# A change to a kernel

A Trainium2 kernel in raw Bass. Each change is traced through the code before it is run; then its result is given, and at the end why.

## The inputs

From the reference program:

~~~python
D_MODEL = 2048
BATCH = 1
SEQ = 512
DEPTH = 1
GLA_HEADS = 4
GLA_KEY_WIDTH = D_MODEL // 2
GLA_VAL_WIDTH = D_MODEL
GLA_DK = GLA_KEY_WIDTH // GLA_HEADS
GLA_DV = GLA_VAL_WIDTH // GLA_HEADS
GLA_GATE_RANK = 16
GLA_GATE_NORMALIZER = 16.0
GLA_CHUNK = 64
CONV_CHANNELS = D_MODEL
CONV_KERNEL = 31
PEER_HEADS = 8
PEER_N_KEYS = 128
PEER_N_EXPERTS = PEER_N_KEYS * PEER_N_KEYS
PEER_DKEY = 256
PEER_HALF = PEER_DKEY // 2
PEER_TOPK = 16
PEER_TOKEN_BLOCK = 128
EPS = 1e-6
IN_SIZES = (GLA_KEY_WIDTH, GLA_KEY_WIDTH, GLA_VAL_WIDTH, GLA_VAL_WIDTH,
            GLA_GATE_RANK, GLA_GATE_RANK, 2 * CONV_CHANNELS, D_MODEL, D_MODEL)
IN_WIDTH = 2 * GLA_KEY_WIDTH + 2 * GLA_VAL_WIDTH + 2 * GLA_GATE_RANK + 2 * CONV_CHANNELS + 2 * D_MODEL
kernel_name = "hybrid_gla_conformer_peer_encoder"
_drawn_inputs = setup_inputs
def setup_inputs(seed: int = 0) -> dict:
    key = jax.random.key(seed)
    ks = jax.random.split(key, 24)
    L, D = DEPTH, D_MODEL
    def nrm(k, shape, scale):
        return jax.random.normal(k, shape, jnp.float32) * scale
    return {
        "x": nrm(ks[0], (BATCH, SEQ, D), 1.0),
        "norm1_g": 1.0 + nrm(ks[1], (L, D), 0.02),
        "w_in": nrm(ks[2], (L, D, IN_WIDTH), D ** -0.5),
        "gla_gk_fwd_w": nrm(ks[3], (L, GLA_GATE_RANK, GLA_KEY_WIDTH), GLA_GATE_RANK ** -0.5),
        "gla_gk_fwd_b": nrm(ks[4], (L, GLA_KEY_WIDTH), 0.1),
        "gla_gk_bwd_w": nrm(ks[5], (L, GLA_GATE_RANK, GLA_KEY_WIDTH), GLA_GATE_RANK ** -0.5),
        "gla_gk_bwd_b": nrm(ks[6], (L, GLA_KEY_WIDTH), 0.1),
        "gla_onorm_g": 1.0 + nrm(ks[7], (L, GLA_HEADS, GLA_DV), 0.02),
        "gla_w_o": nrm(ks[8], (L, GLA_VAL_WIDTH, D), GLA_VAL_WIDTH ** -0.5),
        "conv_w": nrm(ks[9], (L, CONV_KERNEL, CONV_CHANNELS), CONV_KERNEL ** -0.5),
        "conv_b": nrm(ks[10], (L, CONV_CHANNELS), 0.01),
        "conv_ln_g": 1.0 + nrm(ks[11], (L, CONV_CHANNELS), 0.02),
        "conv_ln_b": nrm(ks[12], (L, CONV_CHANNELS), 0.01),
        "conv_w_pw2": nrm(ks[13], (L, CONV_CHANNELS, D), CONV_CHANNELS ** -0.5),
        "w_out": nrm(ks[14], (L, D, D), D ** -0.5),
        "norm2_g": 1.0 + nrm(ks[15], (L, D), 0.02),
        "peer_w_q": nrm(ks[16], (L, D, PEER_HEADS * PEER_DKEY), D ** -0.5),
        "peer_keys": nrm(ks[17], (L, PEER_HEADS, 2, PEER_N_KEYS, PEER_HALF), PEER_HALF ** -0.5),
        "peer_u": nrm(ks[18], (L, PEER_N_EXPERTS, D), D ** -0.5),
        "peer_v": nrm(ks[19], (L, PEER_N_EXPERTS, D), PEER_HEADS ** -0.5),
        "final_norm_g": 1.0 + nrm(ks[20], (D,), 0.02),
    }
def setup_inputs(seed=0):
    import zlib
    import numpy as np
    out = dict(_drawn_inputs(seed))
    spreads = {}
    factors = {'gla_gk_fwd_b': 3.084,
     'gla_gk_bwd_b': 3.06,
     'gla_onorm_g': 46.358,
     'conv_b': 4.042,
     'conv_ln_g': 40.974,
     'conv_ln_b': 80.518,
     'final_norm_g': 23.715,
     'norm2_g': 15.858}
    for name, (base, spread) in spreads.items():
        noise = np.random.default_rng([zlib.crc32(name.encode()), seed]).standard_normal(out[name].shape)
        drawn = base * np.exp(spread * noise) if base else spread * noise
        out[name] = __import__('jax').numpy.asarray(drawn.astype(out[name].dtype))
    for name, factor in factors.items():
        out[name] = (out[name] * factor).astype(out[name].dtype)
    return out
~~~

## The kernel

This version passes the check below. Parts that the changes do not touch are left out, as marked.

~~~python
import concourse.bass as bass
from concourse import mybir
from contextlib import ExitStack
import numpy as np
P = 128
F32 = mybir.dt.float32
U32 = mybir.dt.uint32
I32 = mybir.dt.int32
ALU = mybir.AluOpType
ACT = mybir.ActivationFunctionType
AX = mybir.AxisListType
D = 2048
T = 512
KT = D // P
# ... lines 15 to 23 left out
PH = 8
NK = 128
TOP = 16
# ... lines 27 to 34 left out
T1 = T - P
# ... lines 36 to 39 left out
TN = T1 - PAD
# ... lines 41 to 52 left out
SB_MA1 = SB_OG1 + 32
SB_MA1_LAST = SB_MA1 + 36
SB_GB1 = SB_MA1_LAST + 8
SB_PW1 = SB_GB1 + 16
SB_OUT1 = SB_PW1 + 16
SB_WQ1 = SB_OUT1 + 16
SB_MA2 = SB_WQ1 + 2 * PH
SB_MB2 = SB_MA2 + 32
SB_OUT2 = SB_MB2 + 32
SB_WQ2 = SB_OUT2 + 16
# ... lines 63 to 69 stand in the diff
IT_AT = (2, 5)
X1_AT = 80
GB_AT = 79
XC_AT, SQUARE_AT = 84, 85
RSTD_AT, ROOT_AT, RECIP_AT = 89, 89, 90
SCALE1_AT, SILU1_AT = 91, 91
PW_AT = 95
SCALE2_AT, SILU2_AT = 96, 97
RES1_AT = (103, 105, 107, 109)
# ... lines 79 to 91 stand in the diff
GATE_OUT_AT = 12
SCORES_AT = 13
SUMS_AT, ROOTS_AT, SCALE_AT = 9, 12, 14
QUERY_FROM, QUERY_STEP = 4, 4
class Chain:
    def __init__(self, eng, sem):
        self.eng, self.sem, self.n = eng, sem, 0
    def enter(self):
        self.start = self.n
    def leave(self):
        self.wait()
        self.eng.sem_inc(self.sem, self.start - self.n)
# ... lines 104 to 112 left out
def hold(eng, sem, value, passed):
    eng.wait_ge(sem, value)
    eng.sem_inc(passed, 1)
def hybrid_block(nc, x, x_t, col_rows, w_in, w_v, w_ga, w_gb, w_gk, gk_f_w, gk_b_w, onorm_g, w_o, w_oq, w_pw2, w_pwq, w_out, norm2_g, w_q,
# ... lines 117 to 120 left out
    with ctx:
        def sb(name, shape, dt=F32):
            return ctx.enter_context(nc.sbuf_tensor(name, shape, dt))
        def sem(name):
            return ctx.enter_context(nc.semaphore(name))
        def view(t, off, *shape):
            n = 1
            for s in shape:
                n *= s
            a = t[:, off:off + n]
            if len(shape) == 2:
                a = a.rearrange("p (a b) -> p a b", b=shape[1])
            elif len(shape) == 3:
                a = a.rearrange("p (a b c) -> p a b c", b=shape[1], c=shape[2])
            return a
        arena_h = sb("arena_h", [P, KT * T])
# ... lines 137 to 154 stand in the diff
        x2 = view(arena_o, 0, KT, T)
        cv = view(arena_c, 0, KT, T)
        h2 = view(arena_c, 0, KT, T)
        sq_x = view(arena_c, 0, KT, T)
        rstd_x = view(arena_c, SG, T)
        wgk = view(arena_c, SG + T, KT, 32 + RANK)
        o_ = [0]
        def take(*shape):
            n = 1
# ... lines 164 to 187 left out
        gbc_o = take(D)
        gkw = take(DK)
        glow = take(T)
        assert o_[0] <= SG, o_[0]
        sig0 = view(arena_c, RU, 2, 2, GL)
        upad0 = view(arena_c, RU + 600, 2, P + 2 * PAD)
        sigm0 = view(arena_c, RU + 1024, 2, 512)
        tmp0 = view(arena_c, RU + 4096, 512)
        mg0 = view(arena_c, RU + 6144, 4, 512)
        rstd0 = view(arena_c, RU + 1792, P)
        root0 = view(arena_c, RU + 1920, P)
        mgT0 = view(arena_c, RU + 2048, KT, P)
        sq0 = view(arena_c, RU + 4096, KT, P)
        junk0 = view(arena_c, RU + 6144, KT, P)
        s_0 = cv[:, :, P:2 * P].rearrange("p (c h) n -> p c h n", h=PH)
        u_keep = gate_all[:, 16:31, :].rearrange("p u k -> p (u k)").rearrange("p (t r) -> p t r", r=PAD)
        u_next = idx_all[:, 16:31, :].rearrange("p u k -> p (u k)").rearrange("p (t r) -> p t r", r=PAD).bitcast(F32)
        upad1 = view(arena_c, SG, 2, T1 + 2 * PAD)
        sig1 = view(arena_c, SG + 828, 2, T1)
        sigm1 = view(arena_c, SG + 1596, 2, P)
        sqr1 = view(arena_c, SG, 2, T1)
        rstd1 = view(arena_c, SG + 768, T1)
        tmp1 = view(arena_c, SG + 1200, 2, P)
        sgb1 = view(arena_c, MG, KT, P)
        mgT1 = hT[:, :, 0:P]
        qh1 = view(arena_c, SG + 1596, 2, P)
        s_1 = view(arena_c, MG, 2, PH, NK)
        sigm2 = view(arena_c, SG + 1200, 2, T2)
        mgT2 = hT[:, :, 0:T2]
        h2T2 = view(arena_h, 2 * D, KT, T2)
        gbc2_2 = view(arena_h, D, D)
        junk2 = view(arena_h, 0, KT, P)
# ... lines 220 to 230 stand in the diff
        def topk_work(at, n, **more):
            w, o = {}, at
            for name, shape, kind in (
                    ("vals", (2 * n, TOP), F32), ("s_rep0", (NK,), F32), ("s_rep1", (NK,), F32),
                    ("best", (n, TOP), F32),
                    ("pa", (n, TOP), F32), ("pb", (n, TOP), F32), ("ia", (n, TOP), F32), ("ib", (n, TOP), F32),
                    ("idxf", (2 * n, TOP), F32), ("ee", (n, TOP), F32), ("es", (n,), F32),
                    ("idx_u", (2 * n, TOP), U32), ("pos_u", (n, TOP), U32), ("pos_a", (n, TOP), U32),
                    ("pos_b", (n, TOP), U32)):
                w[name] = view(arena_c, o, *shape)
                if kind == U32:
                    w[name] = w[name].bitcast(U32)
# ... lines 243 to 246 left out
        work_00, end = topk_work(MG + 1280, 1, cand=view(arena_c, MG + 768, TOP * TOP),
                                 cand2=view(arena_c, MG + 1024, TOP * TOP),
                                 onehot=view(arena_c, MG + 1792, 1, TOP, TOP))
        assert end <= MG + 1792
        REST = PH - 1
        def spare(t, off, *shape):
            n = int(np.prod(shape))
            a = cv[:, 8 + t, 2 * P + off:2 * P + off + n]
            return a.rearrange("p (a b) -> p a b", b=shape[1]) if len(shape) == 2 else a
        half = REST * TOP
        work_0 = dict(vals=spare(0, 0, 2 * REST, TOP), s_rep=(spare(1, 0, NK), spare(1, NK, NK)),
# ... lines 258 to 260 left out
                      idx_u=spare(6, 0, 2 * REST, TOP).bitcast(U32), pos_u=spare(7, 0, REST, TOP).bitcast(U32),
                      pos_a=spare(7, half, REST, TOP).bitcast(U32),
                      pos_b=view(arena_c, MG + 256, REST, TOP).bitcast(U32),
                      cand=work_00["cand"], cand2=work_00["cand2"],
                      onehot=cv[:, 0:REST, 2 * P:4 * P].rearrange("p h (a b) -> p h a b", b=TOP))
        work_1, end = topk_work(SG, 1, cand=view(arena_c, SG + 600, TOP * TOP),
                                cand2=view(arena_c, SG + 856, TOP * TOP),
                                onehot=view(arena_c, SG + 856, 1, TOP, TOP))
        assert end <= SG + 600
        work_2, end = topk_work(SG, NB2, cand=view(arena_c, MG + 512, TOP * TOP),
                                cand2=view(arena_c, MG + 768, TOP * TOP),
# ... lines 272 to 285 stand in the diff
        act_g2 = view(arena_h, 2 * D + 544, 2, TOP)
        act_w2 = view(arena_h, 2 * D + 576, 2, TOP)
        gbc_f = view(arena_h, 3 * D, D)
        sq_f = view(arena_c, MG + 2048, KT, P)
        y_last = view(arena_h, 0, D)
        ps = [ctx.enter_context(nc.psum_tensor(f"bank{n}", [P, 512], F32)) for n in range(8)]
        const_step = sem("const_step")
        consts = sem("consts")
        x_in = [sem(f"x_in{b}") for b in range(NB)]
# ... lines 295 to 347 left out
        ln0, ln1 = ({what: sem(f"ln{n}_{what}")
                     for what in ("sum", "xc", "sq", "ms", "root", "scaled", "act")}
                    for n in range(2))
        ln0["added"] = sem("ln0_added")
# ... lines 352 to 362 left out
        n2_h = sem("n2_h")
        n2_tr = sem("n2_tr")
        n2_ev = sem("n2_ev")
        keys_in = sem("keys_in")
        pq_mm = sem("pq_mm")
        pq_ev = sem("pq_ev")
        s_mm = sem("s_mm")
        s_ev = sem("s_ev")
        sm_in = sem("sm_in")
# ... lines 372 to 378 stand in the diff
        w_ready = sem("w_ready")
        diag1_ready = sem("diag1_ready")
        mix1_free = sem("mix1_free")
        idx2_ready = sem("idx2_ready")
        uv_ready = [sem(f"uv_ready{s}") for s in range(SLOTS)]
        dotted2 = sem("dotted2")
        uv_used = sem("uv_used")
        act2_done = sem("act2_done")
        diag_ready = sem("diag_ready")
# ... lines 388 to 407 left out
        def _(sp):
# ... lines 409 to 463 left out
            for half in range(2):
                part = slice(half * (D // 2), (half + 1) * (D // 2))
                sp.wait_ge(fin_y, NB + half)
                sp.dma_start(out_d[NB - 1][:, part], y_last[:, part]).then_inc(out_done, 16)
            sp.wait_ge(out_done, 16 * (NB + 1))
        @block.gpsimd
        def _(pool):
            G = nc.gpsimd
            G.memset(ident[:], 0.0).then_inc(const_step, 1)
# ... lines 473 to 479 stand in the diff
                            pattern=[[1, P]], channel_multiplier=-1).then_inc(consts, 1)
            G.memset(reset, 1.0).then_inc(const_step, 1)
            pool.wait_ge(const_step, 3)
            G.memset(reset.rearrange("p (c t) -> p c t", t=P)[:, :, 0:1], 0.0).then_inc(consts, 1)
            G.iota(iota_i[:], pattern=[[1, TOP]], base=0, channel_multiplier=0).then_inc(const_step, 1)
            pool.wait_ge(const_step, 4)
            G.tensor_copy(iota16[:], iota_i[:]).then_inc(consts, 1)
            for U in range(2 * PH):
                pool.wait_ge(idx_ready, U + 1)
# ... lines 489 to 500 stand in the diff
                with pool.Fori(0, PH // 2) as i:
                    for m in range(2):
                        hold(pool, idx_sem, i * 2 + (idx_first + m + 1), pool_passed)
                        for k in range(TOP):
                            n = m * TOP + k
                            at = bass.IndirectOffsetOnAxis(ap=idx[:, m, k:k + 1], axis=0)
                            hold(pool, uv_used, i * 2 * TOP + (first + n + 1), pool_passed)
                            s = n % SLOTS
                            pool.indirect_dma_start(out=uv_row[s], out_offset=None, in_=uv_tab, in_offset=at)\
                                .then_inc(uv_ready[s], 16)
            pair_gathers(idx_ready, idx_cur, 2 * PH, 0)
            pair_gathers(idx2_ready, idx_cur2, 0, PH * TOP)
        @block.scalar
        def _(act):
# ... lines 515 to 517 left out
            for c in range(4):
                act.wait_ge(x_in[c], 16)
                A(sq_x[:, 4 * c:4 * c + 2, :], hT[:, 4 * c:4 * c + 2, :], ACT.Square).then_inc(n1_sq, 1)
            act.wait_ge(n1_ms, 1)
            A(rstd_x, rstd_x, ACT.Sqrt).then_inc(n1_root, 1)
            act.dma_start(gbc_o, onorm_g.rearrange("a h e -> a (h e)").broadcast_to([P, D])).then_inc(gbc_in, 16)
# ... lines 524 to 580 left out
            act.dma_start(gbc2, norm2_g.broadcast_to([P, D])).then_inc(gbc_in, 16)
# ... lines 582 to 592 left out
            for g in range(4):
                act.wait_ge(ln0["xc"], g + 1)
                A(sq0[:, 4 * g:4 * g + 4, :], cv[:, 4 * g:4 * g + 4, 0:P], ACT.Square).then_inc(ln0["sq"], 1)
            group_gate0(0)
            act.wait_ge(ln0["ms"], 1)
            A(root0, rstd0, ACT.Sqrt).then_inc(ln0["root"], 1)
            def ln_out(ln, t, lo, hi):
                A(cv[:, t, lo:hi], cv[:, t, lo:hi], ACT.Silu, bias=cols[:, t, R_LB:R_LB + 1],
                  scale=cols[:, t, R_LG:R_LG + 1]).then_inc(ln["act"], 1)
            for t in range(KT):
                act.wait_ge(ln0["scaled"], t // 4 + 1)
                ln_out(ln0, t, 0, P)
# ... lines 605 to 641 left out
            def expert(U, k, dots=dotted, ahead=0):
                one = slice(k, k + 1)
                act.wait_ge(dots, U * TOP + (k + 1 + ahead))
                A(act_g[:, one], act_u[:, one], ACT.Gelu).then_inc(act_done, 1)
                act.wait_ge(act_done, U * TOP + (k + 1))
                A(act_w[:, one], act_g[:, one], ACT.Copy, scale=gate_all[:, bass.ds(U, 1), k]).then_inc(w_ready, 1)
            for h in range(PH):
# ... lines 649 to 652 left out
                for n, head in EARLY.items():
# ... lines 654 to 662 left out
            def first_taps(j):
                act.wait_ge(pair["glu1"]["use"], 2 * j + 4)
                for m in range(2):
                    t = 2 * j + m
                    A(cv[:, t, P:T], upad1[:, m, 0:T1], ACT.Identity, bias=cols[:, t, R_CB:R_CB + 1],
                      scale=cols[:, t, R_CW:R_CW + 1]).then_inc(tap1, 1)
            def og1_silu(j, s):
                for m in range(2):
                    act.wait_ge(og1["mm"], 4 * j + 2 * s + m + 1)
                    bank = ps[4 + 2 * s + m][:, 0:T1]
# ... lines 673 to 687 left out
            def beside(s):
                for j in range(8):
                    r = s - TURN_AT[j]
# ... lines 691 to 703 left out
                if 0 <= s - SQUARE_AT < 4:
                    for t in range(4 * (s - SQUARE_AT), 4 * (s - SQUARE_AT) + 4):
# ... lines 706 to 708 left out
                        A(sqr1[:, t % 2, :], cv[:, t, P:T], ACT.Square).then_inc(ln1["sq"], 1)
# ... lines 710 to 722 left out
                if s == PW_AT + 9:
                    act.wait_ge(pair["mb1"]["use"], 2 + 8)
                    act.dma_start(gbc2, norm2_g.broadcast_to([P, D])).then_inc(gbc_in, 16)
# ... lines 726 to 745 left out
                if s == NORM2_AT:
                    act.wait_ge(out2["free"], 4 + 8)
                    act.dma_start(gbc2_2, norm2_g.broadcast_to([P, D])).then_inc(gbc_in, 16)
# ... lines 749 to 751 left out
                if s == NORM2_AT + 1:
                    norm2_root(2)
                    norm2_root(3)
                if NORM2_AT + 3 <= s < NORM2_AT + 5:
                    norm2_out(s - NORM2_AT - 1)
                if s == QUERY2_AT:
                    queries_out(2 * PH, 0, NB2, qh2)
                    scores_out(2 * PH, 0, NB2, lambda c: s_2[:, c])
                if s == STEPS - TOP + SCORES_AT:
                    queries_out(2 * PH + 1, 0, NB2, qh2)
                    act.wait_ge(s_free, 2 * PH + 1)
                    scores_out(2 * PH + 1, 0, NB2, lambda c: s_2[:, c])
            for s in range(len(EARLY) - 1, STEPS):
                if s >= len(EARLY):
                    expert(s // TOP, s % TOP)
# ... lines 767 to 773 stand in the diff
                for k in range(TOP):
                    expert(U, k, dotted2, -STEPS)
                    act.wait_ge(w_ready, U * TOP + (k + 1))
                    act.wait_ge(uv_used, U * TOP + (k + 1 - STEPS))
                    A(diag1[:, k % SLOTS, :], ident[:], ACT.Copy, scale=act_w[:, k:k + 1]).then_inc(diag1_ready, 1)
                    after(k)
            with act.Fori(2 * PH, 3 * PH - 2) as U:
                def head_beside(k):
                    if k == EXP_AT:
# ... lines 783 to 799 left out
            def two_units(i, after):
                for n in range(2 * TOP):
# ... lines 802 to 806 left out
                    A(act_w2[:, m, one], act_g2[:, m, one], ACT.Copy,
                      scale=gate_all[:, bass.ds(i * 2 + (SIDE + m), 1), k]).then_inc(act2_done, 1)
                    act.wait_ge(act2_done, i * 4 * TOP + (2 * n + 2))
                    act.wait_ge(uv_used, i * 2 * TOP + (PH * TOP + n + 1))
                    A(diag[:, n % SLOTS, :], ident[:], ACT.Copy, scale=act_w2[:, m, one]).then_inc(diag_ready, 1)
# ... lines 812 to 820 left out
            def gains_load():
                act.wait_ge(mix1_free, PH + 1)
                act.dma_start(gbc_f, final_g.rearrange("(a d) -> a d", a=1).broadcast_to([P, D])).then_inc(gbc_in, 16)
# ... lines 824 to 831 left out
        def _(dve):
            V = nc.vector
            chain = Chain(dve, dve_chain)
            def mean_square(dst, src, n):
                return V.tensor_scalar(small[:, dst:dst + 1], small[:, src:src + 1], 1.0 / n, EPS, ALU.mult, ALU.add)
            def inverse(dst, src):
                return V.reciprocal(small[:, dst:dst + 1], small[:, src:src + 1])
            for p in pair.values():
                dve.sem_inc(p["use"], 2)
            dve.sem_inc(og1["used"], 4)
# ... lines 842 to 848 stand in the diff
                dve.wait_ge(x_in[c], 16)
                chain.step(V.tensor_tensor(mine, hT[:, 4 * c + 2:4 * c + 4, :], hT[:, 4 * c + 2:4 * c + 4, :], ALU.mult))
                dve.wait_ge(n1_sq, c + 1)
                V.tensor_tensor(sq_x[:, 4 * c:4 * c + 2, :], sq_x[:, 4 * c:4 * c + 2, :], mine, ALU.add)\
                    .then_inc(n1_sum, 1)
            dve.wait_ge(n1_mm, 1)
            V.tensor_scalar(rstd_x, ps[0][:], EPS, None, ALU.add).then_inc(n1_ms, 1)
            dve.wait_ge(n1_root, 1)
            chain.step(V.reciprocal(rstd_x, rstd_x))
# ... lines 858 to 861 left out
            dve.wait_ge(consts, 5)
            dve.wait_ge(gbc_in, 16)
            with dve.Fori(0, HEADS) as h:
# ... lines 865 to 899 left out
                def merge_scores(c):
# ... lines 901 to 905 left out
                    V.copy_predicated(p_t[:, c % 2, :], causal.bitcast(U32), bank[:, 0:P]).then_inc(sc_done, 1)
# ... lines 907 to 934 left out
            with dve.Fori(0, KT // 4) as i:
                chain.enter()
                for m in range(2):
# ... lines 938 to 944 left out
                    for r in range(TAPS):
                        for t in range(2):
                            tile = i * 4 + (2 * m + t)
                            dst = cv[:, bass.ds(tile, 1), 0:P].rearrange("p a t -> p (a t)")
# ... lines 949 to 966 left out
            def add_tiles(first):
                chain.step(V.tensor_tensor(sq0[:, 0:8, :], first[:, 0:8], first[:, 8:16], ALU.add))
                chain.step(V.tensor_tensor(sq0[:, 0:4, :], sq0[:, 0:4, :], sq0[:, 4:8, :], ALU.add))
                chain.step(V.tensor_tensor(sq0[:, 0:2, :], sq0[:, 0:2, :], sq0[:, 2:4, :], ALU.add))
                V.tensor_tensor(sq0[:, 0, :], sq0[:, 0, :], sq0[:, 1, :], ALU.add).then_inc(ln0["added"], 1)
# ... lines 972 to 981 left out
            add_tiles(cv[:, :, 0:P])
            for n in range(8):
                og0_scale(n)
            dve.wait_ge(ln0["sum"], 1)
            for g in range(4):
                dst = cv[:, 4 * g:4 * g + 4, 0:P]
                V.tensor_tensor(dst, dst, ps[0][:, 0:P].unsqueeze(1).broadcast_to([P, 4, P]), ALU.subtract)\
                    .then_inc(ln0["xc"], 1)
            dve.wait_ge(ln0["sq"], 4)
            add_tiles(sq0)
            merge0(0)
            dve.wait_ge(ln0["sum"], 2)
            V.tensor_scalar(rstd0, ps[1][:, 0:P], EPS, None, ALU.add).then_inc(ln0["ms"], 1)
            dve.wait_ge(ln0["root"], 1)
            V.reciprocal(rstd0, root0).then_inc(ln0["ms"], 1)
            dve.wait_ge(ln0["ms"], 2)
            for g in range(4):
                dst = cv[:, 4 * g:4 * g + 4, 0:P]
                V.tensor_tensor(dst, dst, rstd0.unsqueeze(1).broadcast_to([P, 4, P]), ALU.mult)\
                    .then_inc(ln0["scaled"], 1)
# ... lines 1002 to 1009 left out
            def norm2_mean(b):
                dve.wait_ge(n2_sum, b + 1)
                mean_square(36 + b, 32 + b, D).then_inc(n2_ms, 1)
            def norm2(b, gain):
                dve.wait_ge(n2_root, b + 1)
                chain.step(inverse(44 + b, 40 + b))
                V.scalar_tensor_tensor(block_of(h2, b), block_of(x2, b), small[:, 44 + b:45 + b],
                                       gain, ALU.mult, ALU.mult).then_inc(n2_h, 1)
# ... lines 1018 to 1036 left out
            def topk_parts(first, count, nb, scores, w, place_in):
# ... lines 1038 to 1072 left out
                def softmax():
# ... lines 1074 to 1076 left out
                    chain.step(V.tensor_tensor(place_in(gate_all), ee,
# ... lines 1078 to 1098 left out
                    if k == GATE_OUT_AT:
                        softmax()
                return after
            def dot(n):
                there, value = landed(n)
                dve.wait_ge(there, value)
                row = by_tile(slot_of(n)[:, 0:D])
                V.scalar_tensor_tensor(row, row, 1.0, block_of(h2, n // P), ALU.mult, ALU.mult,
                                       accum_out=act_u[:, n % TOP:n % TOP + 1]).then_inc(dotted, 1)
# ... lines 1108 to 1114 stand in the diff
                p = pair["glu1"]
                if j:
                    dve.wait_ge(cv1_done, 2 * j)
                chain.mark(V.tensor_copy(upad1[:, :, 0:PAD], u_keep[:, 2 * j:2 * j + 2, :]))
                chain.step(V.tensor_copy(upad1[:, :, PAD:2 * PAD], u_next[:, 2 * j:2 * j + 2, :]))
                for m in range(2):
                    dve.wait_ge(p["val"], 2 * j + m + 1)
                    dve.wait_ge(p["sig"], 2 * j + m + 1)
                    V.tensor_tensor(upad1[:, m, 2 * PAD:PAD + T1], ps[2 + m][:, 0:TN], sig1[:, m, 0:TN], ALU.mult)\
                        .then_inc(p["use"], 1)
                dve.wait_ge(p["use"], 2 * j + 4)
            def conv1(j, first, end):
                for n in range(first, end):
                    r, m = n // 2, n % 2
                    dst = cv[:, 2 * j + m, P:T]
# ... lines 1130 to 1134 left out
                    ins = V.scalar_tensor_tensor(dst, upad1[:, m, r:r + T1], tap, dst, ALU.mult, ALU.add)
# ... lines 1136 to 1140 left out
            def og1_scale(j, s):
                for m in range(2):
                    t = 4 * j + 2 * s + m
                    dve.wait_ge(og1["sig"], t + 1)
                    V.tensor_tensor(oT[:, t, P:T], ps[4 + 2 * s + m][:, 0:T1], oT[:, t, P:T], ALU.mult)\
# ... lines 1146 to 1175 left out
            def beside(s):
                for j in range(8):
                    r, steps = s - TURN_AT[j], TURN_AT[j + 1] - TURN_AT[j]
# ... lines 1179 to 1184 left out
                if 0 <= s - XC_AT < 4:
                    dve.wait_ge(ln1["sum"], 1)
                    dve.wait_ge(cv1_done, KT)
                    mean = ps[0][:, 0:T1].unsqueeze(1).broadcast_to([P, 2, T1])
                    for g in range(2 * (s - XC_AT), 2 * (s - XC_AT) + 2):
                        dst = cv[:, 2 * g:2 * g + 2, P:T]
                        V.tensor_tensor(dst, dst, mean, ALU.subtract).then_inc(ln1["xc"], 1)
                if s == RSTD_AT:
                    dve.wait_ge(ln1["sq_used"], KT)
                    V.tensor_scalar(rstd1, ps[1][:, 0:T1], EPS, None, ALU.add).then_inc(ln1["ms"], 1)
# ... lines 1195 to 1197 left out
                if 0 <= s - SCALE1_AT < 2:
                    dve.wait_ge(ln1["ms"], 2)
                    for g in range(2 * (s - SCALE1_AT), 2 * (s - SCALE1_AT) + 2):
                        dst = cv[:, 4 * g:4 * g + 4, P:2 * P]
                        V.tensor_tensor(dst, dst, rstd1[:, 0:P].unsqueeze(1).broadcast_to([P, 4, P]), ALU.mult)\
                            .then_inc(ln1["scaled"], 1)
                if 0 <= s - SCALE2_AT < 4:
                    for g in range(2 * (s - SCALE2_AT), 2 * (s - SCALE2_AT) + 2):
                        dst = cv[:, 2 * g:2 * g + 2, 2 * P:T]
                        V.tensor_tensor(dst, dst, rstd1[:, P:T1].unsqueeze(1).broadcast_to([P, 2, T2]), ALU.mult)\
# ... lines 1208 to 1239 left out
            def indices(U):
                V.tensor_copy(idx_cur[:, U % 2, :], idx_all[:, U, :]).then_inc(idx_ready, 1)
# ... lines 1242 to 1246 left out
            for h in range(1, PH):
                find[2 * h - 2]()
                find[2 * h - 1]()
                for n, head in EARLY.items():
# ... lines 1251 to 1256 left out
            chain.step(V.memset(upad1[:, :, PAD + T1:], 0.0))
            for U in range(2 * PH):
# ... lines 1259 to 1262 left out
                for k in range(TOP):
                    s = U * TOP + k
                    if s in EARLY:
                        continue
                    dot(s)
                    takes = s in TURN_AT[:8]
                    if takes:
                        glu1_take(TURN_AT.index(s))
# ... lines 1271 to 1276 left out
                    if s < SUMS_FROM and not takes:
# ... lines 1278 to 1283 left out
            def close(U, b=2):
                dve.wait_ge(uv_used, U * TOP + (TOP + SLOTS - STEPS))
                add_sums(b, 4, mix1_free)
                dve.wait_ge(mix1_free, U + (2 - 2 * PH))
            def unit(U, b, after, closes=2):
                for k in range(TOP):
                    s = k % SLOTS
                    dve.wait_ge(uv_ready[s], (U - 2 * PH) * (16 * TOP // SLOTS) + (HAD + 16 * (k // SLOTS + 1)))
                    row = by_tile(uv_row[s][:, 0:D])
                    V.scalar_tensor_tensor(row, row, 1.0, block_of(h2, b), ALU.mult, ALU.mult,
                                           accum_out=act_u[:, k:k + 1]).then_inc(dotted2, 1)
# ... lines 1295 to 1297 left out
                    if k == COPY_AT:
                        nxt = U + 1
                        V.tensor_copy(idx_cur[:, bass.ds(nxt % 2, 1), :], idx_all[:, bass.ds(nxt, 1), :])\
# ... lines 1301 to 1310 left out
            def final_means(blocks):
                for b in blocks:
                    dve.wait_ge(fin_sum, b + 1)
                    mean_square(52 + b, 48 + b, D).then_inc(fin_ms, 1)
# ... lines 1315 to 1320 left out
            def two_units(b, lu, after, first=False):
                for n in range(2 * TOP):
                    m, k = n // TOP, n % TOP
                    s = n % SLOTS
                    dve.wait_ge(uv_ready[s], (lu + PH) * (16 * TOP // SLOTS) + (HAD + 16 * (n // SLOTS + 1)))
                    row = by_tile(uv_row[s][:, 0:D])
                    V.scalar_tensor_tensor(row, row, 1.0, block_of(h2, b), ALU.mult, ALU.mult,
                                           accum_out=act_u2[:, m, k:k + 1]).then_inc(dotted2, 1)
                    if k == TOP // 2:
                        dve.wait_ge(uv_used, lu * TOP + (PH * TOP + m * TOP + SLOTS))
                        V.tensor_copy(idx_cur2[:, 1 - m:2 - m, :], idx_all[:, bass.ds(lu + (SIDE + m + 1), 1), :])\
                            .then_inc(idx2_ready, 1)
                    if n == LAST_CLOSE_AT:
                        if first:
                            close(SIDE - 1)
                        else:
                            dve.wait_ge(uv_used, lu * TOP + (PH * TOP + SLOTS))
                            add_sums(b, 4, mix_free)
                            dve.wait_ge(mix_free, lu + 2)
                    if n == TOP + LAST_CLOSE_AT:
                        dve.wait_ge(uv_used, lu * TOP + (PH * TOP + TOP + SLOTS))
# ... lines 1342 to 1356 left out
            dve.wait_ge(uv_used, 2 * PH * TOP + SLOTS)
# ... lines 1358 to 1361 left out
            for half in range(2):
                part = slice(half * (D // 2), (half + 1) * (D // 2))
# ... lines 1364 to 1368 left out
        def _(pe):
            M = nc.tensor.matmul
# ... lines 1371 to 1375 left out
                                                   src(4 * g + q), ident[:])
                    last.then_inc(done, 1)
            def tile_ready(n, i=None, per=0):
                if i is None:
                    pe.wait_ge(w_in_slot[n % RING], 16 * (n // RING + 1))
                else:
                    pe.wait_ge(w_in_slot[n % RING], i * (16 // RING * per) + 16 * (n // RING + 1))
            pe.sem_inc(w_used, RING - 1)
            pe.wait_ge(consts, 2)
# ... lines 1385 to 1391 stand in the diff
                pe.wait_ge(n1_done, k + 1)
                last = M(ps[6][0:32 + RANK, :], wgk[:, k, :], hT[:, k, :], start=k == 0, stop=k == KT - 1)
            last.then_inc(glow_mm, 1)
            def project(slot, act_in, bank, lo=0, hi=T, at=0):
                for k in range(KT):
                    last = M(ps[bank][:, at:at + hi - lo], w_tile(slot)[:, k, :], act_in[:, k, lo:hi],
                             start=k == 0, stop=k == KT - 1)
                    if k == 0:
                        last.then_inc(w_used, 1)
                return last
            def scores(h, c):
                if c >= 2:
                    pe.wait_ge(sc_done, h * 4 + (c - 1))
                for d in range(2):
                    for m in range(MT):
                        last = M(ps[4 + c % 2][:, d * P:d * P + P], km[:, d, m, c * P:c * P + P],
# ... lines 1408 to 1417 left out
            for h in range(HEADS):
# ... lines 1419 to 1427 left out
                for u in range(4):
                    rank = slice(32 * (u // 2), 32 * (u // 2) + RANK)
                    M(ps[4 + u][:], gkw[rank, (u % 2) * P:(u % 2) * P + P], glow[rank, :],
                      start=True, stop=True).then_inc(z_mm, 1)
                pe.wait_ge(q_ev, h * 4 + 4)
                for s in range(4):
                    tile_ready(4 + s, h, HEAD_TILES)
                    for k in range(QUART):
                        kk = s * QUART + k
                        for b in range(NB):
                            last = M(ps[b][:], hT[:, kk, b * P:b * P + P], w_quart(s)[:, k, :],
# ... lines 1439 to 1453 left out
                for j, c in enumerate((3, 2, 1)):
                    if j == 2:
                        pe.wait_ge(ub_done, h * 6 + 2)
                    for m in range(MT):
                        M(ps[2 * (j % 2) + m][:], kmT[:, c, 1, m * P:m * P + P], v_tok[:, c, :],
                          start=True, stop=True).then_inc(ub_mm, 1)
                pe.wait_ge(ub_done, h * 6 + 6)
                for c in range(NB):
                    if c < NB - 1:
# ... lines 1463 to 1465 left out
                        for m in range(MT):
                            M(ps[m][:], kmT[:, c, 0, m * P:m * P + P], v_tok[:, c, :],
# ... lines 1468 to 1479 left out
                    for n, (lhs, rhs) in enumerate(terms):
                        last = M(ps[6 + c % 2][:], lhs, rhs, start=n == 0, stop=n == len(terms) - 1)
# ... lines 1482 to 1493 left out
                with pe.Fori(0, KT // 4) as i:
                    for m in range(2):
                        pe.wait_ge(p["use"], i * 2 + (base + m + 1))
                        two_tiles(first + 4 * m, i, 8, hT, 4 + 2 * m, lo, hi).then_inc(p["gate"], 1)
                        two_tiles(first + 4 * m + 2, i, 8, val_in, 5 + 2 * m, lo, hi).then_inc(p["val"], 1)
            pairs("glu0", SB_GLU0, hT, 0, GL)
            for n in range(8):
                if n == 4:
                    pe.wait_ge(pair["glu0"]["use"], 2 + 8)
# ... lines 1503 to 1509 stand in the diff
                    for k in range(QUART):
                        kk = s * QUART + k
                        last = M(ps[bank][:], tokens[:, kk, 0:P], w_quart(s)[:, k, :],
                                 start=kk == 0, stop=kk == KT - 1)
                        if k == 0:
                            last.then_inc(w_used, 1)
                return last
            def groups0(first, val_in, base):
                p = pair["m0"]
                for n in range(4):
                    m = n % 2
                    pe.wait_ge(p["use"], base + n + 1)
                    columns(first + 8 * n, None, 0, hT, 4 + 2 * m).then_inc(p["gate"], 1)
# ... lines 1523 to 1529 stand in the diff
            groups0(SB_MB0, cv, 4)
            def merged_turn(g):
                pe.wait_ge(mg0_done, g + 1)
                for q in range(4):
                    last = nc.tensor.transpose(ps[2 + g][:, q * P:q * P + P], mg0[:, g, q * P:q * P + P], ident[:])
                last.then_inc(mg0_tr, 1)
            for g in range(4):
                merged_turn(g)
            def project_out(i, first, lhs, nb, bank0, out, ready=None):
                for g in range(2):
                    for s in range(4):
# ... lines 1541 to 1543 left out
                        for k in range(QUART):
                            kk = s * QUART + k
                            for b in range(nb):
                                if kk == 0:
                                    pe.wait_ge(out["free"], i * (2 * nb) + (g * nb + b + 1))
                                last = M(ps[bank0 + g * nb + b][:], lhs(kk, b), w_quart(s)[:, k, :],
# ... lines 1550 to 1556 left out
            def norm2_turn(b):
                pe.wait_ge(n2_h, b + 1)
# ... lines 1559 to 1562 left out
            def head_scores(hg, m, nb, qh):
                for c in range(2):
                    pe.wait_ge(pq_ev, hg * 2 + (c + 1))
                    key = keysT[:, bass.ds((hg % PH) * 2 + c, 1), :].rearrange("p a n -> p (a n)")
                    for b in range(nb):
                        last = M(ps[4 * m + 2 + c][:, b * NK:b * NK + NK], qh[:, c, b * P:b * P + P], key,
# ... lines 1569 to 1608 left out
            for a in range(2):
                ma1(SB_MA1_LAST + 4 * a, 0, 8, a, 6 + a + 1)
            def mb1_gate(n):
                if n >= 4:
                    pe.wait_ge(pair["mb1"]["sig"], n - 3)
                two_tiles(SB_GB1 + 2 * n, None, 0, hT, 4 + n % 4, P, 2 * P).then_inc(pair["mb1"]["gate"], 1)
            pe.wait_ge(pair["ma1"]["use"], 2 + 8)
            for n in range(4):
                mb1_gate(n)
# ... lines 1618 to 1629 stand in the diff
            with pe.Fori(0, KT // 4) as i:
                for m in range(2):
                    pe.wait_ge(pair["mb1"]["use"], i * 2 + (m + 1))
                    two_tiles(SB_PW1 + 2 * m, i, 4, cv, 2 + m, P, 2 * P).then_inc(pair["mb1"]["val"], 1)
            pe.wait_ge(mg1_done, 8)
            pe.wait_ge(pair["mb1"]["sig"], 8)
            with pe.Fori(0, 2) as i:
                project_out(i, SB_OUT1, lambda kk, b: mgT1[:, kk, :], 1, 4, out1)
            norm2_turn(1)
            pe.wait_ge(n2_ev, 8)
# ... lines 1640 to 1643 left out
            pairs("m2", SB_MA2, oT, 2 * P, T)
            pe.wait_ge(pair["m2"]["use"], 2 + 8)
            pe.wait_ge(ln1["act"], 2 * KT)
            pairs("m2", SB_MB2, cv, 2 * P, T, 8)
            pe.wait_ge(pair["m2"]["use"], 2 + 16)
            with pe.Fori(0, 2) as i:
                project_out(i, SB_OUT2, lambda kk, b: mgT2[:, kk, b * P:b * P + P], NB2, 0, out2)
            for b in range(2, NB):
                norm2_turn(b)
            pe.wait_ge(n2_ev, 16)
# ... lines 1654 to 1660 stand in the diff
                    last = M(ps[4 + q][:], diag1[:, s % SLOTS, :], slot_of(s)[:, D + q * 512:D + q * 512 + 512],
                             start=s == SUMS_FROM, stop=s == STEPS - 1)
                last.then_inc(uv_used if s >= STEPS - SLOTS else row_used, 1)
                if s == QUERY2_AT:
                    head_scores(2 * PH, 0, NB2, qh2)
                first = (s - QUERY2_AT - 1) * QUERY_STEP
                if 0 <= first < 2 * KT:
                    for step in range(first, first + QUERY_STEP):
                        c, kk = step // KT, step % KT
                        if kk == 0:
                            tile_ready(SB_WQ2 + 2 + c, 0, 4)
                        last = M(ps[c][:, 0:T2], w_tile(2 + c)[:, kk, :], h2T2[:, kk, :],
# ... lines 1673 to 1677 left out
                if s == STEPS - TOP + SCORES_AT:
                    head_scores(2 * PH + 1, 0, NB2, qh2)
            def products(i, heads):
                for m in range(2):
                    for k in range(TOP):
# ... lines 1683 to 1685 left out
                        pe.wait_ge(diag1_ready, i * 2 * TOP + (STEPS - SUMS_FROM + n + 1))
                        for q in range(4):
                            last = M(ps[4 + q][:], diag1[:, k % SLOTS, :], uv_row[k % SLOTS][:, D + q * 512:D + q * 512 + 512],
# ... lines 1689 to 1693 left out
                        if 0 <= first < 2 * KT:
                            for step in range(first, first + QUERY_STEP):
# ... lines 1696 to 1698 left out
                                last = M(ps[c][:, 0:T2], w_tile(2 * m + c)[:, kk, :], h2T2[:, kk, :],
# ... lines 1700 to 1709 left out
            with pe.Fori(0, (UNITS - SIDE) // 2) as i:
                for n in range(2 * TOP):
                    m, k = n // TOP, n % TOP
                    s = n % SLOTS
# ... lines 1714 to 1718 left out
                    for q in range(4):
                        last = M(ps[4 * m + q][:], diag[:, s, :], uv_row[s][:, D + q * 512:D + q * 512 + 512],
# ... lines 1721 to 1730 left out
def laid_out(inputs):
# ... lines 1732 to 1735 left out
    ga = OGK + 2 * RANK + 2 * D
    out["w_ga"] = in_quarters(w_in[:, ga:ga + D])
    out["w_gb"] = in_quarters(w_in[:, ga + D:])
# ... lines 1739 to 1745 left out
    rows = np.concatenate([inputs["norm1_g"], inputs["conv_b"], inputs["conv_ln_g"], inputs["conv_ln_b"],
                           inputs["conv_w"][0], decay_b], axis=0)
    out["col_rows"] = rows.reshape(ROWS, KT, P).transpose(2, 1, 0)
    for name in ("gla_w_o", "conv_w_pw2", "peer_w_q"):
        out[name] = in_tiles(inputs[name][0])
    out["w_out"] = in_quarters(inputs["w_out"][0])
    out["peer_uv"] = np.concatenate([inputs["peer_u"][0], inputs["peer_v"][0]], axis=1)
    return out
def kernel(**inputs):
    import numpy as np
# ... lines 1756 to 1762 stand in the diff
        a = np.ascontiguousarray(inputs[name])
        arrays["in_" + name] = a
        args.append(nc.dram_tensor("in_" + name, a.shape, mb.dt.from_np(a.dtype), kind="ExternalInput").ap())
    out = nc.dram_tensor("out_0", (1, T, D), mb.dt.float32, kind="ExternalOutput").ap()
    hybrid_block(nc, *args, out)
    r = run_bass_kernel_spmd(nc, [arrays], core_ids=[0])
    return r.results[0]["out_0"]
~~~

## The check

Each version is built for the chip and then run in the instruction-level simulator with its race detector on. The run must end, and the outputs must be finite and agree with the reference within bounds. A version can fail by a data race, a semaphore race, a deadlock, NaN or inf, wrong values, a read of memory that it has not written, or a refusal by the build. The simulator fills memory that was never written with NaN and refuses most reads of bytes that still belong to an earlier tile. The race detector takes semaphore waits and drains, with what follows from them, as order. Queue order serves between TensorE's matmuls and transposes, except in the row-tile case below; on another engine it does not order a compute instruction's write after an earlier compute instruction's read, whatever the distance. It also counts as data races, when nothing orders them, two engines on one PSUM bank and 32-partition quadrant, reads included; two matmuls from different row tiles of one tiling mode into one bank and quadrant; and two Pool instructions in which different Q7 cores both read or both write the same 16 partitions, the cores being counted from each operand's start partition. A wait on an engine's compute instruction covers its earlier compute instructions. Most reads of SBUF or PSUM bytes last written under another tensor's name are refused, padding included.

## Change 1, to the kernel above

~~~diff
--- before.py
+++ after.py
@@ -63,7 +63,6 @@
 UNITS = NB * PH
 SIDE = 3 * PH
 STEPS = 2 * PH * TOP
-FIRST_SLOTS = 3
 SLOTS = 4
 TURN_AT = (3, 14, 25, 36, 46, 55, 64, 73, 81)
 OG_AT = (4, 7)
@@ -79,13 +78,13 @@
 NORM1_AT = 110
 QUERY1_AT = 115
 FIND_AT = 5
-EARLY = {0: 3, 1: 4, 2: 5}
+EARLY = {0: 3, 1: 4, 2: 5, 3: 6}
 M2_AT, M2_EVERY = P + 4, 5
 X2_AT = P + 46
 RES2_AT = (P + 85, P + 89, P + 93, P + 97)
 NORM2_AT = P + 98
 QUERY2_AT = P + 109
-FOUR_FROM, SUMS_FROM = P + 104, P + 106
+SUMS_FROM = P + 106
 COPY_AT = 11
 CLOSE_AT, LAST_CLOSE_AT = 0, 1
 EXP_AT = 11
@@ -137,18 +136,18 @@
         arena_o = sb("arena_o", [P, KT * T])
         YB = KT * T
         YB = KT * T
-        RU, MG = YB, YB + 2 * FIRST_SLOTS * D
+        RU, MG = YB, YB + 2 * SLOTS * D
         SG = MG + 4096
-        arena_c = sb("arena_c", [P, SG + 2080])
+        arena_c = sb("arena_c", [P, SG + 1932])
         wring = sb("wring", [P, RING * TILE])
         ident = sb("ident", [P, P])
-        ones_d = sb("ones_d", [P, P])
         iota_i = sb("iota_i", [P, TOP], I32)
         iota16 = sb("iota16", [P, TOP])
         cols = sb("cols", [P, KT, ROWS])
         small = sb("small", [P, 64])
         idx_all = sb("idx_all", [P, UNITS + 1, TOP], U32)
         gate_all = sb("gate_all", [P, UNITS, TOP])
+        ones_d = gate_all[:, PH:2 * PH, :].rearrange("p u k -> p (u k)")
         hT = view(arena_h, 0, KT, T)
         h2T = view(arena_h, 0, KT, T)
         oT = view(arena_o, 0, KT, T)
@@ -220,11 +219,11 @@
         qh2 = view(arena_c, SG + 1200, 2, T2)
         junk_h = hT[:, :, 0:P]
         s_2 = view(arena_c, MG, 2, NB2, NK)
-        first_row = [view(arena_c, RU + s * 2 * D, 2 * D) for s in range(FIRST_SLOTS)]
-        act_u = view(arena_c, SG + 2000, TOP)
-        act_g = view(arena_c, SG + 2016, TOP)
-        act_w = view(arena_c, SG + 2032, TOP)
-        idx_cur = view(arena_c, SG + 2048, 2, TOP).bitcast(U32)
+        uv_row = [view(arena_c, RU + s * 2 * D, 2 * D) for s in range(SLOTS)]
+        act_u = view(arena_c, SG + 1852, TOP)
+        act_g = view(arena_c, SG + 1868, TOP)
+        act_w = view(arena_c, SG + 1884, TOP)
+        idx_cur = view(arena_c, SG + 1900, 2, TOP).bitcast(U32)
         gbc2 = view(arena_c, MG, D)
         keysT = view(arena_c, MG + 2048, 2 * PH, NK)
         qh0 = view(arena_c, MG, 2, P)
@@ -272,14 +271,11 @@
                                 onehot=view(arena_c, MG + 1024, NB2, TOP, TOP))
         assert end <= SG + 1200
         diag1 = cols[:].rearrange("p k r -> p (k r)")[:, 0:SLOTS * P].rearrange("p (s f) -> p s f", f=P)
-        uv_row = [view(arena_h, 0, 2 * D)] + [first_row[s % FIRST_SLOTS] for s in range(FOUR_FROM - 3, FOUR_FROM)]
-        HAD = 16 * (STEPS - FOUR_FROM) // SLOTS
+        HAD = 16 * STEPS // SLOTS
         def slot_of(n):
-            return first_row[n % FIRST_SLOTS] if n < FOUR_FROM else uv_row[(n - FOUR_FROM) % SLOTS]
+            return uv_row[n % SLOTS]
         def landed(n):
-            if n < FOUR_FROM:
-                return row_ready[n % FIRST_SLOTS], 16 * (n // FIRST_SLOTS + 1)
-            return uv_ready[(n - FOUR_FROM) % SLOTS], 16 * ((n - FOUR_FROM) // SLOTS + 1)
+            return uv_ready[n % SLOTS], 16 * (n // SLOTS + 1)
         idx_cur2 = view(arena_c, SG + 1760, 2, TOP).bitcast(U32)
         diag = view(arena_h, 2 * D, SLOTS, P)
         act_u2 = view(arena_h, 2 * D + 512, 2, TOP)
@@ -372,7 +368,6 @@
         sm_exp = sem("sm_exp")
         s_free = sem("s_free")
         idx_ready = sem("idx_ready")
-        row_ready = [sem(f"row_ready{s}") for s in range(FIRST_SLOTS)]
         dotted = sem("dotted")
         row_used = sem("row_used")
         act_done = sem("act_done")
@@ -473,7 +468,7 @@
             pool.wait_ge(const_step, 1)
             G.affine_select(out=ident[:], in_=ident[:], compare_op=ALU.not_equal, fill=1.0, base=0,
                             pattern=[[-1, P]], channel_multiplier=1).then_inc(consts, 1)
-            G.memset(ones_d[:], 1.0 / D).then_inc(consts, 1)
+            G.memset(ones_d, 1.0 / D).then_inc(consts, 1)
             G.memset(causal, 1.0).then_inc(const_step, 1)
             pool.wait_ge(const_step, 2)
             G.affine_select(out=causal, in_=causal, compare_op=ALU.is_ge, fill=0.0, base=0,
@@ -489,12 +484,7 @@
                 for k in range(TOP):
                     n = U * TOP + k
                     at = bass.IndirectOffsetOnAxis(ap=idx_cur[:, U % 2, k:k + 1], axis=0)
-                    if n < FOUR_FROM:
-                        pool.wait_ge(row_used, n + 1)
-                    else:
-                        pool.wait_ge(row_used, n)
-                        if n == FOUR_FROM:
-                            pool.wait_ge(n2_h, 4)
+                    pool.wait_ge(row_used, n + 1)
                     pool.indirect_dma_start(out=slot_of(n), out_offset=None, in_=uv_tab, in_offset=at)\
                         .then_inc(landed(n)[0], 16)
             def pair_gathers(idx_sem, idx, idx_first, first):
@@ -767,7 +757,7 @@
                 if s >= SUMS_FROM:
                     k = s % TOP
                     act.wait_ge(w_ready, s + 1)
-                    act.wait_ge(row_used, s)
+                    act.wait_ge(row_used, s + 1)
                     A(diag1[:, s % SLOTS, :], ident[:], ACT.Copy, scale=act_w[:, k:k + 1]).then_inc(diag1_ready, 1)
                 beside(s)
             def unit_on_diag(U, after):
@@ -842,7 +832,7 @@
             for o in (out0, out1):
                 dve.sem_inc(o["free"], 2)
             dve.sem_inc(out2["free"], 4)
-            dve.sem_inc(row_used, FIRST_SLOTS)
+            dve.sem_inc(row_used, SLOTS)
             dve.sem_inc(mix_free, 2)
             for c in range(4):
                 mine = sq_x[:, 4 * c + 2:4 * c + 4, :]
@@ -1108,7 +1098,7 @@
             def add_row(n):
                 b, k = n // P, n % TOP
                 dve.wait_ge(w_ready, n + 1)
-                dve.wait_ge(row_used, n + FIRST_SLOTS)
+                dve.wait_ge(row_used, n + SLOTS)
                 V.scalar_tensor_tensor(block_of(x2, b), by_tile(slot_of(n)[:, D:2 * D]),
                                        act_w[:, k:k + 1], block_of(x2, b), ALU.mult, ALU.add).then_inc(row_used, 1)
             def glu1_take(j):
@@ -1385,7 +1375,7 @@
             for c in range(4):
                 pe.wait_ge(n1_sum, c + 1)
                 for m in range(2):
-                    last = M(ps[0][:], ones_d[:], sq_x[:, 4 * c + m, :], start=c + m == 0, stop=c == 3 and m == 1)
+                    last = M(ps[0][:], ones_d, sq_x[:, 4 * c + m, :], start=c + m == 0, stop=c == 3 and m == 1)
             last.then_inc(n1_mm, 1)
             pe.wait_ge(wgk_in, 16)
             for k in range(KT):
@@ -1503,7 +1493,7 @@
                 two_tiles(SB_OG0 + 2 * n, None, 0, hT, n, 0, P).then_inc(og0["mm"], 1)
             pe.wait_ge(og0["used"], 1)
             pe.wait_ge(ln0["added"], 1)
-            M(ps[0][:, 0:P], ones_d[:], sq0[:, 0, :], start=True, stop=True).then_inc(ln0["sum"], 1)
+            M(ps[0][:, 0:P], ones_d, sq0[:, 0, :], start=True, stop=True).then_inc(ln0["sum"], 1)
             def columns(first, i, per, tokens, bank):
                 for s in range(4):
                     tile_ready(first + s, i, per)
@@ -1523,7 +1513,7 @@
                     columns(first + 8 * n + 4, None, 0, val_in, 5 + 2 * m).then_inc(p["val"], 1)
                     if base + n == 0:
                         pe.wait_ge(ln0["added"], 2)
-                        M(ps[1][:, 0:P], ones_d[:], sq0[:, 0, :], start=True, stop=True).then_inc(ln0["sum"], 1)
+                        M(ps[1][:, 0:P], ones_d, sq0[:, 0, :], start=True, stop=True).then_inc(ln0["sum"], 1)
             pe.wait_ge(og0["used"], 8)
             groups0(SB_MA0, oT, 0)
             pe.wait_ge(ln0["act"], KT)
@@ -1618,12 +1608,12 @@
             pe.wait_ge(pair["glu1"]["use"], 2 + KT)
             pe.wait_ge(cv1_done, KT)
             for t in range(KT):
-                last = M(ps[0][:, 0:T1], ones_d[:], cv[:, t, P:T], start=t == 0, stop=t == KT - 1)
+                last = M(ps[0][:, 0:T1], ones_d, cv[:, t, P:T], start=t == 0, stop=t == KT - 1)
             last.then_inc(ln1["sum"], 1)
             for n in range(4):
                 for t in range(4 * n, 4 * n + 4):
                     pe.wait_ge(ln1["sq"], t + 1)
-                    M(ps[1][:, 0:T1], ones_d[:], sqr1[:, t % 2, :], start=t == 0, stop=t == KT - 1)\
+                    M(ps[1][:, 0:T1], ones_d, sqr1[:, t % 2, :], start=t == 0, stop=t == KT - 1)\
                         .then_inc(ln1["sq_used"], 1)
                 mb1_gate(4 + n)
             pe.wait_ge(ln1["act"], KT)
@@ -1654,7 +1644,7 @@
             for c in range(2):
                 tile_ready(SB_WQ2 + c, 0, 4)
                 project(SB_WQ2 + c, h2T2, c, 0, T2).then_inc(pq_mm, 1)
-            pe.wait_ge(row_used, SUMS_FROM + FIRST_SLOTS)
+            pe.wait_ge(row_used, SUMS_FROM + SLOTS)
             for s in range(SUMS_FROM, STEPS):
                 pe.wait_ge(diag1_ready, s - SUMS_FROM + 1)
                 for q in range(4):
@@ -1756,7 +1746,7 @@
     import concourse.bacc as bacc
     from concourse import mybir as mb
     from concourse.bass_utils import run_bass_kernel_spmd
-    nc = bacc.Bacc("TRN2", target_bir_lowering=False, num_devices=1)
+    nc = bacc.Bacc("TRN2", target_bir_lowering=False, num_devices=1, dynamic_dma_scratch_size=1024)
     arrays, args = {}, []
     inputs = laid_out({name: np.asarray(a) for name, a in inputs.items()})
     for name in _INS:
~~~

### Trace

**Step 1. Hunks in the diff's order.**
- Constants: `FIRST_SLOTS` and `FOUR_FROM` go. `EARLY` gains `3: 6`. `TURN_AT = (3, 14, ...)` is only context.
- Arena: `MG` and `SG` move by 4096 floats; the tail shrinks from 2080 to 1932; `ones_d` becomes `gate_all[:, 8:16, :]`.
- Views: `uv_row` has four slots at `RU`; `act_u`, `act_g`, `act_w`, `idx_cur` move to SG+1852..1932.
- `HAD`, `slot_of`, `landed`: one ring of four on `uv_ready`; `row_ready` goes.
- Pool: one wait `row_used >= n + 1`; the `n2_h` wait goes. `G.memset(ones_d, ...)`.
- ACT: diag wait `s` becomes `s + 1`. DVE: initial `row_used` is 4; `add_row` waits `n + SLOTS`.
- PE: `ones_d` operands; wait `SUMS_FROM + SLOTS`.
- Builder: `dynamic_dma_scratch_size=1024`.

**Step 2. Space.** YB = 16·512 = 8192, MG = 8192 + 16384 = 24576, SG = 28672, arena_c = 30604 floats = 122416 B. Before: MG = 20480, SG = 24576, arena_c = 26656 floats = 106624 B. Growth is 15792 B, less 512 B for `ones_d`: 15280 B. The Trainium skill's SBUF page puts the SWDGE scratch at 16 KiB per partition; if the new argument sets it in bytes, 15360 B are released, 80 B more than the growth. The ring question: a gather of 128 rows gives each engine about 8 data descriptors plus a completion, 9. Rings over 16 partitions of 1024 B give 16384 B, or 64 descriptors of 16 B per engine. Four gathers in flight take 36. The layout at this size is not stated, so a small doubt remains; nothing printed breaks.

**Step 3. Tail views.** `sigm1` and `qh1` end at SG+1596+256 = 1852, where `act_u` starts; then 1868, 1884, 1900, and `idx_cur` ends at 1932, the arena's end. `wgk` ends at SG+512+768 = 1280. `sig1` ends at 1596, `sigm2` at 1712. No new overlap.

**Step 4. `ones_d` inside `gate_all`.** 8 units of 16 are 128 floats, so the operand is still [128, 128]. Pool writes it under the name it is read by. Does a gate write reach units 8..15 before the last mean matmul? Block 0 heads write units 0..7; `u_keep` starts at unit 16. The last printed use is the `sqr1` matmul, and DVE at `RSTD_AT` = 89 waits `ln1["sq_used"]` for KT. Block 1 queries begin at `QUERY1_AT` = 115, so DVE's gate writes for 8..15 follow that wait. Ordered.

**Step 5. Ring counts.** Gather n reuses the slot of n-4. `row_used` starts at 4, and completion of row n-4 makes it n+1: the wait is `n + 1`. n=0 needs 1, n=4 needs 5, n=255 needs 256 = 4 + 252, row 251 being the last that increments `row_used` (rows 252..255 go to `uv_used`). `add_row(0)` waits 4. PE waits 234 + 4 = 238, all DVE adds. ACT's diag wait for s=234 is 235, row 230 done; for s=238 it is 239, PE's row 234. `HAD` = 16·256/4 = 1024, and 64 gathers per slot give 64·16 = 1024. For U=16, k=0 the wait is 1040. For U=17, k=0 it is 1104. All agree, and DVE's and PE's increments are separated by the 238 wait. The dropped `n2_h` wait protected arena_h, which the ring no longer touches.

**Step 6. `EARLY` against the turn schedule, DVE.** The main loop reads:
`if s in EARLY: continue`, then `dot(s)`, `takes = s in TURN_AT[:8]`, `if takes: glu1_take(TURN_AT.index(s))`.
Before, the early keys were 0, 1, 2, so s=3 reached `takes` and ran `glu1_take(0)`. Now 3 is a key: s=0..3 all continue, s=4 is the first through, and 4 is not in `TURN_AT`. The next match is s=14, which is `glu1_take(1)`. Is `glu1_take(0)` issued elsewhere? The printed call is only this one. Lines 1251 to 1256, under `for n, head in EARLY.items()`, are left out; they served keys 0..2, none of which is a turn step, and they come before the `upad1` tail memset at line 1257. No printed line supplies the call.

**Step 7. The same key on ACT.** `for s in range(len(EARLY) - 1, STEPS)` started at 2 and now starts at 3, with `beside(s)` in the body. So `beside(2)`, where r = 2 - `TURN_AT[0]` = -1, is no longer called there. The only printed purpose of starting one step below the first `expert` is `beside` at that step, and its turn-relative work is in left-out lines 691 to 703. If something runs at r = -1, such as a sigmoid for the pair, it also vanishes for j=0. Step 6 does not depend on this.

**Step 8. Following the missing take.** `glu1["use"]` begins at 2 through `dve.sem_inc(p["use"], 2)`. `glu1_take(0)` would add 1 for each m, reaching 4. ACT's `first_taps(0)` has `act.wait_ge(pair["glu1"]["use"], 2 * j + 4)`, that is 4. The other printed source is `glu1_take(1)` at DVE step 14, which would raise it, but it first waits `cv1_done >= 2`, and before that DVE must pass steps 4 to 13.
ACT is in program order, so while it stands in `first_taps(0)` it issues no further `expert`. `add_row(n)` on DVE waits `w_ready >= n + 1`, which only `expert` raises, and Pool's gather n waits `row_used >= n + 1`, raised by `add_row`. If ACT stops before step 14's expert, `dot` finds no rows and DVE stops too. Exactly which step calls `first_taps(0)` is left out, but it has to fall inside turn 0, before s=14, as its taps start the sum that `conv1(0, ...)` extends and `cv1_done` closes. ACT waits for DVE's take, and DVE waits for ACT's weights or for turn 0's convolution. PE's pair 1 needs more `use` as well.

**Step 9. Weighing.** Buffers, ring counts and `ones_d` close. The extra early entry swallows step 3, which carries the first convolution turn on DVE, and shifts ACT's first `beside` too. That fault does not depend on the schedule. The forecast is a hang around turn 0; the residual doubt is left-out lines that might issue the take, and the small descriptor scratch.

Verdict before the run: it deadlocks (chance of passing: 7 in 100).

### Result

The version deadlocked.

~~~text
DeadlockException: Deadlock detected!
simulate(): machine quiescent with 17 timeline(s) still parked — deadlock:
  core 0 I-1266: parked on SemWait { wait: SyncWait { sync_type: semaphore, id: 228, ant_name: Some("row_used"), wait_mode: sem_ge_imm, wait_value: Some(9), wait_reg: None }, receive_overhead_ns: 8 }
  core 0 I-14128: parked on SemWait { wait: SyncWait { sync_type: semaphore, id: 164, ant_name: Some("glu1_use"), wait_mode: sem_ge_reg, wait_value: None, wait_reg: Some("PE_tmp_14124") }, receive_overhead_ns: 12 }
  core 0 I-3200: parked on SemWait { wait: SyncWait { sync_type: semaphore, id: 164, ant_name: Some("glu1_use"), wait_mode: sem_ge_imm, wait_value: Some(4), wait_reg: None }, receive_overhead_ns: 8 }
[cut]
~~~

## Trying a fix

Steps 6 to 8 found it: `glu1_use` at 4 is ACT's `first_taps(0)`, `row_used` at 9 is Pool's gather 8, lacking row 4, and the register wait on `glu1_use` is PE's; the rest is cut. `TURN_AT` must move, since `EARLY` took its first step.

~~~diff
--- before.py
+++ after.py
@@ -65,5 +65,5 @@
 STEPS = 2 * PH * TOP
 SLOTS = 4
-TURN_AT = (3, 14, 25, 36, 46, 55, 64, 73, 81)
+TURN_AT = (4, 14, 25, 36, 46, 55, 64, 73, 81)
 OG_AT = (4, 7)
 IT_AT = (2, 5)
~~~

Step 4 is the first that is not in `EARLY`, so DVE runs `glu1_take(0)` there, and ACT's loop from 3 again calls `beside` one step before the turn. All four early rows stay. The first turn shrinks from 11 steps to 10, a length that the turn from 36 already has, so the left-out split of taps likely copes. A race or wrong values that the hang hid, in `ones_d` or the smaller descriptor scratch, remain possible but less likely. Chance of passing: 84 in 100.

The patched version passed the check.

The pass confirms that the first turn has to begin at a step that DVE's loop runs, and that ten steps suffice for that turn in the simulator; it was not run on a chip. The patch cures the fault and keeps all four early rows. It gives up one step of the first turn. Taking `3: 6` out of `EARLY` would mend the same clash but drop part of the change. That the taps split well over ten steps was a guess at left-out lines.

## Why change 1 failed

The rule, from the code: a step skipped as early may not carry a turn. DVE's `if s in EARLY: continue` stands before `glu1_take`, so a key equal to an entry of `TURN_AT` removes that take from the program. Before the change `EARLY` ended at 2 and the first turn stood at 3, which protected it. A chip would hang too, since the two increments of `glu1_take(0)` do not exist in the program.

The trace in hindsight. The forecast was right, and step 6 decided it. One clause of step 8 is too wide: "If ACT stops before step 14's expert, `dot` finds no rows". Gather 14 needs `row_used` 15, that is rows 0 to 10 added, so after a late stop `dot(14)` could find its row, and DVE would stop in `glu1_take(1)` at the latest: PE, short of `use` 3, never raises `val` to the 3 that it waits for. Here rows 4 to 7 could be gathered and row 4 was never added, so DVE stopped in `add_row(4)` or before it, perhaps in turn 0's convolution; the cut message and the left-out lines do not show which. DVE stops in each case, so the conclusion stands.

Step 7, on ACT's first `beside`, and step 8's placing of `first_taps(0)` inside turn 0 rested on left-out lines; the message supports the second. The patched version leaves ACT's loop at `len(EARLY) - 1`, which is 3, again one step before the first turn, and passed. No run lost that `beside` alone, so whether its loss would stop the kernel is open.

The patched version kept the arena, `ones_d` and the four-slot ring as they were, so the doubts of steps 2 to 5 are settled for the simulator only; the smaller descriptor scratch on a chip was not run.

To carry over. When a table of early steps grows, check each new key against every other schedule whose events the skipped loop body carries, and check each loop whose start is computed from that table's length.
